# A change to a kernel

A Trainium2 kernel in raw Bass. Each change is traced through the code before it is run; then its result is given, and at the end why.

## The inputs

From the reference program:

~~~python
D_MODEL = 1024
BATCH = 1
SEQ = 1024
DEPTH = 2
GRID_W = 64
CTX_LEN = 256
EPS = 1e-6
NEG = -1e30
Q_BLOCK = 128
ROPE_DIM = 64
ROPE_THETA = 10000.0
A_HEADS = 8
A_KV_HEADS = 2
A_HEAD_DIM = ROPE_DIM
A_WINDOW = 128
B_HEADS = 4
B_HEAD_DIM = ROPE_DIM
C_HEADS = 4
C_Q_RANK = 256
C_KV_RANK = 128
C_NOPE_DIM = 128
C_ROPE_DIM = ROPE_DIM
C_V_DIM = 128
D_HEADS = 8
D_HEAD_DIM = 64
D_WIN_ROWS = 8
D_WIN_COLS = 16
MIX_EVEN = A_HEADS * A_HEAD_DIM + B_HEADS * 2 * B_HEAD_DIM
MIX_ODD = C_HEADS * C_V_DIM + D_HEADS * D_HEAD_DIM
EVEN_SPLITS = (A_HEADS * A_HEAD_DIM, A_KV_HEADS * A_HEAD_DIM, A_KV_HEADS * A_HEAD_DIM, B_HEADS * 2 * B_HEAD_DIM, B_HEADS * 2 * B_HEAD_DIM, B_HEADS * 2 * B_HEAD_DIM, MIX_EVEN)
ODD_SPLITS = (C_Q_RANK, C_KV_RANK, C_ROPE_DIM, D_HEADS * D_HEAD_DIM, D_HEADS * D_HEAD_DIM, D_HEADS * D_HEAD_DIM, MIX_ODD)
IN_EVEN = sum(EVEN_SPLITS)
IN_ODD = sum(ODD_SPLITS)
DEPTH_2 = 1
PLE_DIM = 256
HEAD_DIM = 64
ATTN_WIDTH = D_MODEL // 2
SSM_GROUP = 16
def setup_inputs(seed=0):
    out = dict(first_inputs(seed))
    for name, value in second_inputs(seed + 1).items():
        if name != "x":
            out[name + "_2"] = value
    return out
def setup_inputs(seed=0):
    import zlib
    import numpy as np
    out = dict(_drawn_inputs(seed))
    spreads = {}
    factors = {'ev_norm_g': 8.0,
     'ev_b_ada': 3.395,
     'ev_a_sink': 8.0,
     'ev_b_lambda': 8.0,
     'ev_b_subln_g': 8.0,
     'od_norm_g': 8.0,
     'od_b_ada': 4.978,
     'od_c_q_norm_g': 8.0,
     'od_c_kv_norm_g': 8.0,
     'od_d_rpb': 8.0,
     'final_norm_g': 3.056,
     'mix_norm_2': 8.0,
     'q_norm_2': 8.0,
     'k_norm_2': 8.0,
     'lambda_re_2': 64.0,
     'lambda_im_2': 55.016,
     'log_dt_2': 57.976,
     'b_re_2': 64.0,
     'b_im_2': 64.0,
     'c_re_2': 64.0,
     'c_im_2': 64.0,
     'b_glu_2': 40.836,
     'ple_norm_2': 64.0,
     'p_2': 2.893,
     'w_ple_gate_2': 4.329,
     'w_ple_proj_2': 2.895}
    for name, (base, spread) in spreads.items():
        noise = np.random.default_rng([zlib.crc32(name.encode()), seed]).standard_normal(out[name].shape)
        drawn = base * np.exp(spread * noise) if base else spread * noise
        out[name] = jnp.asarray(drawn.astype(out[name].dtype))
    for name, factor in factors.items():
        out[name] = (out[name] * factor).astype(out[name].dtype)
    return out
~~~

## The kernel

This version passes the check below. Parts that the changes do not touch are left out, as marked.

~~~python
import math
from contextlib import ExitStack
import numpy as np
import concourse.bass as bass
from concourse import mybir
F32 = mybir.dt.float32
ACT = mybir.ActivationFunctionType
ALU = mybir.AluOpType
AX_X = mybir.AxisListType.X
P = 128
D = 1024
KC = D // P
S = 1024
# ... lines 14 to 17 left out
MASKED = -3e30
HD = 64
# ... lines 20 to 26 left out
def shape_constants():
# ... lines 28 to 37 left out
    window = np.where(np.abs(np.arange(384)[None] - P - p) <= 128, 0.0, MASKED)
    delta = p - (np.arange(1024)[None] - 7 * P)
    mult = dilated_multiplicity(delta)
# ... lines 41 to 47 left out
    add = lambda ok: np.where(ok, 0.0, MASKED)
    grid = np.concatenate([add(np.tile(row_ok, (1, 3)) & col_ok), add(row_ok)], 1)
    f32 = lambda a: np.ascontiguousarray(a, dtype=np.float32)
    return {
        "k_ident": np.eye(P, dtype=np.float32),
        "k_select": f32(np.repeat(np.arange(P)[:, None, None] % 32 == np.arange(2)[None, :, None], P, axis=2).reshape(P, 2 * P)),
# ... lines 54 to 57 left out
        "k_mask_window": f32(window),
        "k_mask_dilated": f32(dilated),
        "k_mask_grid": f32(grid),
    }
# ... lines 62 to 80 stand in the diff
        ins.then_inc(self.full, 1)
    def consumed(self, ins, f):
        ins.then_inc(self.drained[self.side[f]], 1)
def build(nc, io, out):
    x, ctx_in = io["x"][0], io["ctx"][0]
    ctx = ExitStack()
    with ctx:
        def sb(name, n, dt=F32):
            return ctx.enter_context(nc.sbuf_tensor(name, [P, n], dt))
        def sem(name):
            return ctx.enter_context(nc.semaphore(name))
        dram = lambda name, shape: nc.dram_tensor(name, shape, F32, kind="Internal").ap()
# ... lines 93 to 113 left out
        RQ = sb("RQ", 16384)
        RW = sb("RW", 2 * 4096)
        RP = sb("RP", 7168)
        RX = sb("RX", 3 * 1024)
        RS = sb("RS", 4 * 512)
# ... lines 119 to 138 left out
        main = Ring(psum, [0, 1, 2, 3, 4], sem("main_full"), {"act": sem("main_read_act"), "dve": sem("main_read_dve"), "context": sem("main_context_read")})
        turn = Ring(psum, [5, 6], sem("turn_full"), {"act": sem("turn_read_act"), "dve": sem("turn_read_dve")})
# ... lines 141 to 153 left out
        s_w = [sem(f"weights{i}_loaded") for i in range(6)]
# ... lines 155 to 165 left out
        s_stage = sem("stage_ready")
# ... lines 167 to 172 left out
        s_table = sem("bias_tables_step")
        s_tables = sem("bias_tables_ready")
        s_sink = sem("sink_columns_ready")
        s_pexp = sem("pair_probabilities_ready")
# ... lines 177 to 182 stand in the diff
        s_scaled = sem("columns_scaled")
        s_rload = [sem(f"inverses{i}_loaded") for i in range(2)]
        s_inverse = {kind: sem(f"{kind}_sums_inverted") for kind in ACROSS}
        s_inverses = {kind: sem(f"{kind}_inverses_stored") for kind in ACROSS}
# ... lines 187 to 254 left out
        weights = []
        slot_weights = [[] for _ in range(6)]
        def new_weights(src, k, ncols, slot=None):
# ... lines 258 to 266 left out
        def w_buf(n):
            w = weights[n]
            o, home = (w["slot"] % 2 * 4096, RW) if w["slot"] < 2 else ((w["slot"] - 2) * 4096, RQ)
            return home[:, o:o + w["k"] * w["c"]].rearrange("p (k c) -> p k c", k=w["k"])
        def wait_weights(eng, n):
            eng.wait_ge(s_w[weights[n]["slot"]], 16 * weights[n]["loads"] * (weights[n]["nth"] + 1))
# ... lines 273 to 276 left out
        def plan_ada_chunk(a):
            j = len(a["w"]) + (0 if a["part"] == "cols" else 4)
            step = {"n": None, "fill": None, "turned": []}
            if len(a["w"]) < a["chunks"]:
                first = a["layer"] == 0 and a["part"] == "cols"
# ... lines 282 to 297 left out
        def plan_groups(tiles, gain, modulated, by_columns=False):
# ... lines 299 to 301 left out
                g = {"tiles": tiles[at:at + n], "first": xn_count[0] + at, "after": None, "gain": gain, "mod": modulated,
                     "j": 1 if tiles[at] >= NT else 0, "by_columns": by_columns, "fills": [None] * KC, "planned": 0, "side": None}
# ... lines 304 to 321 left out
            r = {"kind": "norm", "tiles": [{"t": t, "x": new_x(), "rq": new_rms(), "xn": xn_count[0] + i}
                                           for i, t in enumerate(tiles)], "groups": gs, "jobs": jobs}
# ... lines 324 to 328 left out
        def plan_proj(src, k, ncols, kind, tiles, dst, side="dve", turns=0, lhs=None, gain=None, y=None, turned_by=None,
                      back=False, hooks=None, jobs={}, needs={}):
            n = new_weights(src, k, ncols)
            r = {"kind": kind, "w": n, "dst": dst, "turns": turns, "lhs": lhs or "h", "gain": gain, "y": y, "tiles": [],
                 "back": back}
# ... lines 334 to 347 left out
                r["tiles"].append(j)
# ... lines 349 to 371 left out
        def plan_crossed(srcs, dsts, columns, rows_at, first_at):
            ws = [new_weights(src, KC, 512) for src in srcs]
            r = {"kind": "crossed", "w": ws, "dst": dsts, "context": [], "quads": [], "columns": [], "rows": [], "first_at": first_at}
            for b in range(4):
                r["context"].append(main.new("dve" if b % 2 else "act"))
            for g in range(2):
                r["columns"].append(new_columns(hT3[:, :, 512 * g:512 * g + 512], columns[g]))
            for i, n in enumerate(ws):
                for b in range(2):
                    block = [w_buf(n)[:, :, 256 * b + P * j:256 * b + P * j + P] for j in range(2)]
                    view = rows_at[2 * i + b].rearrange("p (i k t) -> p i k t", i=4, k=4)
                    r["rows"].append(new_rows(None, *block, [view[:, j] for j in range(4)]))
                for g in range(2):
                    for b in range(2):
                        q = new_quad(r["columns"][g], r["rows"][2 * i + b])
                        q["to"] = [dsts[i][:, 2 * b + j, 512 * g:512 * g + 512] for j in range(2)]
# ... lines 388 to 394 stand in the diff
            r = {"kind": kind, "w": n, "dst": dst, "turns": turns, "lhs": "h", "gain": gain, "y": y, "tiles": [], "back": back,
                 "plain": [], "seven": [], "slab": new_slab(n, pieces), "first_at": first_at}
            def tile(t):
                return {"t": t, "m": None, "hook": None, "jobs": [], "needs": None}
            def number_turn(j):
                if turns:
                    j["f"] = turn.new(turned_by or ("act" if j["t"] % 2 else "dve"))
                    j["st"] = new_stage(j["f"])
            if kind == "gate":
                first = len(y_free)
# ... lines 405 to 411 stand in the diff
            for t in tiles[plain::2]:
                a, b = tile(t), tile(t + 1)
                at = 2048 * (row_pairs[0] % 2)
                view = sums_at[:, at:at + 2048].rearrange("p (i k t) -> p i k t", i=4, k=4)
                q = new_quad(r["slab"], new_rows(hT3, t, t + 1, [view[:, i] for i in range(4)]))
                q["a"], q["b"] = a, b
                for j in (b, a) if kind == "qknorm" else ():
                    j["rq"] = new_rms()
                number_turn(b)
                number_turn(a)
                r["seven"].append(q)
                r["tiles"] += [a, b]
            if kind == "gate":
                y_free[first:] = [(s_stage, j["st"] + 1) for j in r["tiles"]]
            return r
        y_free = []
        gated_count, scaled_count = [0], [0]
        def plan_across(src, dst, columns, sums_at, first_at, y, inverse, context, back, ahead=()):
# ... lines 430 to 465 left out
        def plan_direct(src, k, blocks, ntok, dst, rhs="h"):
            n = new_weights(src, k, src.shape[2])
            r = {"kind": "direct", "w": n, "dst": dst, "rhs": rhs, "fills": []}
            for b, c0 in enumerate(blocks):
                for t0 in range(0, ntok, 512):
                    m = main.new("act" if len(r["fills"]) % 2 else "dve")
                    r["fills"].append({"m": m, "b": b, "c0": c0, "t0": t0, "n": min(512, ntok - t0)})
                    weights[n]["last"] = m
            return r
        block_count = [0]
# ... lines 476 to 481 stand in the diff
                if u["first"]:
                    block_count[0] += 1
                u["block"] = block_count[0] - 1
# ... lines 485 to 495 left out
                cuts = list(range(len(tiles) % 4 if kind == "diff" else 0, len(tiles), 4))
# ... lines 497 to 546 left out
            if kind == "diff":
                steps = [(b, kk) for b in range(3) for kk in range(KC)]
                spare, context, done = {}, [], 0
# ... lines 550 to 564 left out
                for at in range(len(pairs)):
                    number_unit(at + 2)
                    ask(pairs[at], at, 6)
                    if at in spare and spare[at][0][1] == 0:
                        context.append(main.new("context"))
                assert not todo
                return {"kind": kind, "pairs": pairs, "scale": scale, "asides": list(asides), "spare": spare, "context": context}
            number_scores(pairs[0])
            for at, u in enumerate(pairs):
# ... lines 574 to 578 left out
                    nxt = pairs[at + 1]
                    number_scores(nxt)
                    ask(nxt, at, 4 if kind in HALVES else 6)
                if kind in ACROSS:
# ... lines 583 to 588 stand in the diff
                    if at >= 2 and kind not in ACROSS:
                        pairs[at - 2]["back"] = main.new("dve")
            if kind in HALVES and kind not in ACROSS:
# ... lines 592 to 598 stand in the diff
            gs = plan_groups(tiles, gain, modulated, kind == "gated")
            for g in gs[1:] if kind == "gated" else ():
                g["side"] = "act"
            r = {"kind": kind, "w": ws, "yT": yT, "src": src, "dst": dst, "tiles": [], "groups": gs, "gated_here": False,
# ... lines 603 to 605 left out
                r["tiles"].append({"t": t, "m": [None, None], "x": new_x(), "xn": xn_count[0] + i, "rq": None, "rq2": None, "at": i,
                                   "turned": None})
            def turn_later(i):
                r["tiles"][i]["turned"] = turn.new("act")
            r["embedded"], r["later"] = {}, {}
            if kind == "plain":
# ... lines 612 to 616 left out
                pair = {"at": p, "tiles": r["tiles"][2 * p:2 * p + 2], "quads": [None, None]}
                r["pairs_out"].append(pair)
                for name in ("rq", "rq2") if kind == "final" else ("rq",):
                    for j in pair["tiles"]:
# ... lines 621 to 626 left out
                        for i, j in enumerate(pair["tiles"]):
# ... lines 628 to 640 left out
        stages = []
        with_ctx, tokens = list(range(NTC)), list(range(NT))
        ada_w = io["ev_w_ada"][0]
        even_cols, even_rows = plan_ada(ada_w, 0, "cols", True), plan_ada(ada_w, 0, "rows", True)
# ... lines 645 to 660 left out
            r["tiles"] = [{"t": t, "m": main.new("dve"), "hook": None, "jobs": jobs.get(t, []), "now": now.get(t, []),
                           "needs": {4: gs[1], 8: gs[2]}.get(t)} for t in tiles]
            for j in r["tiles"]:
# ... lines 664 to 666 left out
                    r["tiles"][i]["f"] = turn.new("act")
                    r["tiles"][i]["st"] = new_stage(r["tiles"][i]["f"])
                if j["t"] >= 4:
                    number_turns(j["jobs"])
            weights[n]["last"] = r["tiles"][-1]["m"]
# ... lines 672 to 680 left out
        def short_first(k0, w):
            cuts = [0] + list(range(w % 512, w + 1, 512))
            return [{"at": a, "k0": k0 + a, "w": b - a, "add": None} for a, b in zip(cuts, cuts[1:]) if b > a]
        def banded_pieces(t, mask):
# ... lines 685 to 687 left out
            tiles = (list(range(lo, hi)) if t < NT else []) + list(range(NT, NTC))
            return local + [{"at": at, "k0": S, "w": L, "add": None}], tiles
        pairs = []
        for t in with_ctx:
            for hp in range(4):
                pieces, tiles = banded_pieces(t, lambda t, lo, hi: mask_window[:, (lo - t + 1) * P:(hi - t + 1) * P])
                pairs.append({"t": t, "hp": hp, "first": hp == 0, "last": hp == 3, "pieces": pieces, "key_tiles": tiles,
# ... lines 695 to 706 stand in the diff
            for h in range(4):
                pairs.append({"t": t, "hp": h, "first": h == 0, "last": h == 3, "pieces": short_first(k0, S + L - k0),
                              "key_tiles": list(range(k0 // P, NTC)),
                              "qk": [[(qbT[b:b + 64, h, t * P:(t + 1) * P], kbT[b:b + 64, h, :]) for b in (0, 64)]],
                              "v": vb, "vc": [128 * h], "y": 128 * h, "to": y_even[t * P:(t + 1) * P, 512:1024]})
        att_diff = plan_pairs("diff", pairs, HD ** -0.5, [odd_cols])
        stages.append(att_diff)
        yT = q_view(0, 8, 1280)
        at = lambda home, *cs: [home[:, c:c + 1024] for c in cs]
        columns = [at(RQ, 10240, 11264, 12288, 13312), at(RQ, 14336, 15360) + at(RX, 0, 1024)]
        gate_homes = RP[:, 2048:6144], RP[:, 6144:6400]
        stages.append(plan_across(kview(we[:, 2304:2816]), yT[:, 0:4, :], columns, *gate_homes, y_window, inverse_window, True, False,
                                  att_diff["context"]))
        att_diff["next"] = stages[-1]
# ... lines 721 to 750 left out
        pairs = []
# ... lines 752 to 776 left out
        pairs = []
# ... lines 778 to 787 left out
        at = lambda home, *cs: [home[:, c:c + 1024] for c in cs]
# ... lines 789 to 803 left out
        stages += [prep,
# ... lines 805 to 808 left out
                   ] + [plan_seven(kind, kview(w2[:, c:c + 512]), ts, dst_j, 0, homes[j % 2], RP[:, 0:4096], YR[:, 0:256],
                                   gain=gain, turned_by="act")
# ... lines 811 to 816 left out
        pairs = []
# ... lines 818 to 873 left out
        ple = {"kind": "ple", "w": [], "tiles": [], "pairs_ple": [], "slabs": [], "order": []}
# ... lines 875 to 879 left out
        ple["tiles"] = [{"t": t, "x": new_x(), "fg": [None, None], "fp": [None, None], "jobs": [[], []]} for t in tokens]
        for p in range(4):
            pair = {"at": p, "tiles": ple["tiles"][2 * p:2 * p + 2], "quads": [None, None]}
# ... lines 883 to 887 left out
                    for i, j in enumerate(pair["tiles"]):
# ... lines 889 to 896 left out
                        pair["tiles"][i]["fp"][c] = main.new("dve")
# ... lines 898 to 902 left out
        for i, st in enumerate(stages):
# ... lines 904 to 911 left out
            if i < out_even["tiles"][0]["x"]:
# ... lines 913 to 916 left out
        def wait_x(eng, i):
            eng.wait_ge(s_x[i % 4], 16 * (i // 4 + 1))
# ... lines 919 to 922 left out
        def first_column(kind, t):
            return 256 if kind == "latent_in" and t >= NT else 0
# ... lines 925 to 951 left out
                    for j in s["tiles"]:
# ... lines 953 to 966 left out
        last_norm = all_stages[1]["tiles"][-1]["xn"]
# ... lines 968 to 980 left out
            v = RP[:, at:at + P * len(ch["tiles"])].rearrange("p (i q) -> p i q", q=P)
# ... lines 982 to 1000 left out
            t0, n = g["tiles"][0] * P, len(g["tiles"]) * P
# ... lines 1002 to 1007 left out
        def wait_turns_free(eng, f):
            turn.wait_full(eng, f)
# ... lines 1010 to 1046 left out
        def _(sp):
            row = lambda ap, n: ap.rearrange("(a n) -> a n", a=1).broadcast_to([P, n])
            for n in range(n_weights):
                w = weights[n]
                if w["before"] is not None:
                    (early if w["before"] in even_cols["w"] else main).wait_full(sp, weights[w["before"]]["last"])
# ... lines 1053 to 1059 left out
                if n == even_cols["w"][1]:
                    sp.dma_start(w_buf(f)[:, 0:4, :], weights[f]["src"][:, 0:4, :]).then_inc(s_half, 16)
                if n == even_cols["w"][3]:
                    sp.dma_start(w_buf(f)[:, 4:KC, :], weights[f]["src"][:, 4:KC, :]).then_inc(s_w[weights[f]["slot"]], 16)
                if n in even_cols["w"]:
                    for i in range(2):
                        sp.dma_start(w_buf(n)[:, :, 256 * i:256 * i + 256], w["src"][:, :, i, :]).then_inc(s_w[w["slot"]], 16)
                elif n != f:
                    sp.dma_start(w_buf(n), w["src"]).then_inc(s_w[w["slot"]], 16)
# ... lines 1069 to 1073 left out
                j = ple["tiles"][i]
# ... lines 1075 to 1078 left out
                sp.wait_ge(s_final[r], 32 * len(range(r, len(ple["tiles"]), 4)))
        @block.gpsimd
        def _(gp):
# ... lines 1082 to 1087 left out
            def store_x(j, dst):
                s = j["x"] % 4
                gp.dma_start(dst, x_slot(j["x"])).then_inc(s_xs[s], 16)
# ... lines 1091 to 1095 left out
                    turn.wait_full(gp, out_mix["tiles"][i - 3]["turned"])
# ... lines 1097 to 1119 left out
            for si, st in enumerate(stages):
                k = st["kind"]
                if k == "norm":
                    for j in st["tiles"]:
# ... lines 1124 to 1140 left out
                elif k == "ssm_prep":
                    turn.wait_drained(gp, prep["wt"][-1])
                    gp.dma_start(end_weights, RP[:, 0:4096]).then_inc(s_kept[0], 16)
                    gp.wait_ge(s_ca, 1)
                    gp.dma_start(out_weights[0], RQ[:, 8192:10496]).then_inc(s_kept[1], 16)
                    gp.dma_start(out_weights[1], RP[:, 4096:6400]).then_inc(s_kept[1], 16)
# ... lines 1147 to 1149 left out
                    for i in [q["rows"]["after"] for q in dilated_queries["seven"][:2]]:
                        gp.dma_start(rotations[:, 2048 * i:2048 * i + 2048], RP[:, 2048 * i:2048 * i + 2048]).then_inc(s_kept[3 + i], 16)
                elif k in PAIRS:
# ... lines 1153 to 1156 left out
                        gp.wait_ge(s_xn, out_odd["tiles"][-1]["xn"] + 1)
# ... lines 1158 to 1166 left out
                    def build_tables(hp):
# ... lines 1168 to 1170 left out
                        gp.wait_ge(s_table, table_step(gp.tensor_scalar(rpb_rows, rpb_rows, HD ** 0.5, None, ALU.mult)))
# ... lines 1172 to 1189 left out
                        gp.tensor_scalar(slots[:, 2 * (u["at"] % 3):2 * (u["at"] % 3) + 2, u["w"]],
                                         sink[:, 2 * u["hp"]:2 * u["hp"] + 2], 1.0, None, ALU.mult).then_inc(s_sink, 1)
# ... lines 1192 to 1204 left out
                    for at in range(len(ps) + late):
# ... lines 1206 to 1214 left out
                        if k in HALVES and k not in ACROSS:
                            main.wait_drained(gp, u["back"])
# ... lines 1217 to 1255 left out
                    for j in st["tiles"]:
# ... lines 1257 to 1281 left out
                    ts = st["tiles"]
# ... lines 1283 to 1297 left out
                elif k == "ssm":
# ... lines 1299 to 1304 left out
                    gp.memset(RP[:, 0:4096], 0.0).then_inc(s_loc0, 1)
# ... lines 1306 to 1356 left out
                    load_y_and_gate(out_mix["tiles"][0])
                    gp.dma_start(p_nat, io["p_2"][0, 0].rearrange("(t p) c -> p t c", p=P)).then_inc(s_p, 16)
                    store_gate(st["gates"][12])
                    for j in out_mix["tiles"][1:3]:
# ... lines 1361 to 1365 left out
                    ts = st["tiles"]
                    for i, j in enumerate(ts):
                        if i < 4:
                            gp.wait_ge(s_xn, out_mix["tiles"][4 + i]["xn"] + 1)
# ... lines 1370 to 1373 left out
        def _(pe):
            def lhs_of(kind, t, k):
                if kind == "h":
                    return hT3[:, k, t * P:(t + 1) * P]
                if kind == "h8":
                    return hT3[:, k, t:S:8]
                return (cqT if kind == "cq" else ckvT)[:, k, t * P:(t + 1) * P]
# ... lines 1381 to 1383 left out
            def turn_groups(jobs):
                for g, k in jobs:
                    if k == 0:
                        pe.wait_ge(s_xn, g["first"] + len(g["tiles"]))
                    f = g["fills"][k]
                    turn.wait_free(pe, f)
                    for i in range(len(g["tiles"])):
# ... lines 1391 to 1436 left out
                    last = pe.transpose(turn.bank(f)[:, b * P:(b + 1) * P], y_tile(j["at"])[:, P * b:P * b + P], ident[:, :])
# ... lines 1438 to 1539 left out
                for j in st["tiles"][:4]:
# ... lines 1541 to 1545 left out
                    for j in st["tiles"][:2]:
# ... lines 1547 to 1550 left out
                    for j in st["tiles"][2:4]:
# ... lines 1552 to 1556 left out
                for j in st["tiles"]:
# ... lines 1558 to 1569 left out
                        turn_stage(st, st["tiles"][i])
# ... lines 1571 to 1578 left out
            for si, st in enumerate(stages):
# ... lines 1580 to 1584 left out
                    unturned = (st, st["tiles"][-1])
# ... lines 1586 to 1589 left out
                    ts = st["tiles"]
# ... lines 1591 to 1609 left out
                                    for j in pair["tiles"]:
# ... lines 1611 to 1618 left out
                                for i, j in enumerate(pair["tiles"]):
# ... lines 1620 to 1625 left out
                            for i, j in enumerate(pair["tiles"]):
# ... lines 1627 to 1677 left out
                elif k == "direct":
# ... lines 1679 to 1682 left out
                    for e in st["fills"]:
                        main.wait_free(pe, e["m"])
                        kn = weights[n]["k"]
                        for kk in range(kn):
                            last = pe.matmul(main.bank(e["m"])[:, 0:e["n"]], w_buf(n)[:, kk, e["c0"]:e["c0"] + P],
                                             src[:, kk, e["t0"]:e["t0"] + e["n"]], start=kk == 0, stop=kk == kn - 1)
                        main.written(last)
# ... lines 1690 to 1694 left out
                elif k in PROJ:
                    settle()
                    n = st["w"]
                    wait_weights(pe, n)
                    for j in st["plain"] if "seven" in st else st["tiles"]:
# ... lines 1700 to 1719 stand in the diff
                            turn_stage(*unturned)
                        unturned = (st, j) if st["turns"] else None
                        turn_groups(j["jobs"])
                    if k == "latent_in":
                        pending.append((turn, st["tiles"][-3]["f"]))
                        continue
                    if "seven" in st:
                        to_turn = [None, unturned] if unturned is not None else carried
                        unturned = None
                        for p in st["seven"]:
# ... lines 1730 to 1752 left out
                        fs = [(main, st["tiles"][-1]["m"])]
# ... lines 1754 to 1757 left out
                elif k in PAIRS:
# ... lines 1759 to 1783 left out
                            for i, (lane, at, _) in enumerate(ch["tiles"]):
# ... lines 1785 to 1788 left out
                                    if i == len(ch["tiles"]) - 1:
# ... lines 1790 to 1792 left out
                        for i, (lane, at, _) in enumerate(ch["tiles"]):
# ... lines 1794 to 1796 left out
                    def pair_values(u, chunks):
# ... lines 1798 to 1800 left out
                        for ch in u["turns"][chunks]:
                            for f in ch.get("halves", [ch["f"]]):
                                ch["ring"].wait_drained(pe, f)
                            for i, (lane, at, kt) in enumerate(ch["tiles"]):
# ... lines 1805 to 1811 left out
                                first, final = at == 0, at == n_last * P
# ... lines 1813 to 1819 left out
                    def turn_back(u):
                        pe.wait_ge(s_ot, u["g"] + 1)
                        main.wait_free(pe, u["back"])
                        main.written(pe.transpose(main.bank(u["back"])[:, 0:P], pair_out(u["g"]), ident[:, :]))
                    if k == "diff":
                        for u in ps[:2]:
                            scores(u, u["pieces"])
                        for i, u in enumerate(ps):
# ... lines 1828 to 1836 left out
                            for b, kk in st["spare"].get(u["at"], ()):
# ... lines 1838 to 1843 left out
                                if kk == 0:
                                    main.written(last)
                                elif kk == KC - 1:
# ... lines 1847 to 1850 left out
                    if k in HALVES:
                        for i, u in enumerate(ps):
                            for nxt in ps[i + 1:i + 2]:
                                scores(nxt, nxt["pieces"])
                            if i:
                                pair_values(ps[i - 1], slice(None))
                            for nxt in ps[i + 1:i + 2]:
                                if nxt["aside"]:
# ... lines 1859 to 1864 stand in the diff
                            pair_values(ps[-1], slice(None))
                            pe.wait_ge(s_inverse[k], 1)
                            main.wait_free(pe, st["inverses"])
                            n = sums_of(st).shape[1]
                            main.written(pe.transpose(main.bank(st["inverses"])[0:n, 0:P], sums_of(st), ident[:, :]))
# ... lines 1870 to 1957 left out
                    turn_product(out_mix["tiles"][0])
                    gate_job()
                    turn_product(out_mix["tiles"][1])
# ... lines 1961 to 1977 left out
                                for j in pair["tiles"][::-1]:
# ... lines 1979 to 2153 left out
        def _(dve):
# ... lines 2155 to 2168 left out
            def drained(ring, ins, f):
                sig(ins, ring.drained[ring.side[f]])
# ... lines 2171 to 2192 left out
            def rope(ps, heads, st_out, t, f=None):
# ... lines 2194 to 2222 left out
            def turned(st, j):
                turn.wait_full(dve, j["f"])
                dst = st["dst"]
# ... lines 2226 to 2397 left out
            def out_pairs(st, product):
                plain, ts_ = st["gated_here"], st["tiles"]
# ... lines 2400 to 2523 left out
            for si, st in enumerate(stages):
# ... lines 2525 to 2557 left out
                elif k == "crossed":
                    main.wait_full(dve, st["context"][0])
# ... lines 2560 to 2564 left out
                    for b in (1, 3):
                        f = st["context"][b]
                        main.wait_full(dve, f)
                        drained(main, dve.tensor_copy(st["dst"][1][:, b, S:S + L], main.bank(f)[:, 0:L]), f)
# ... lines 2569 to 2577 left out
                elif k == "across":
# ... lines 2579 to 2591 left out
                    for i, q in enumerate(st["quads"]):
# ... lines 2593 to 2617 left out
                        if i == 0:
                            for n, e in enumerate(st["context_loads"]):
                                for b in (2 * n, 2 * n + 1):
                                    if b < st["ahead"]:
                                        dve.wait_ge(s_context_gate, b + 1)
                                    else:
                                        main.wait_drained(dve, st["context"][b])
# ... lines 2625 to 2633 left out
                elif k == "direct":
                    for e in st["fills"]:
                        if main.side[e["m"]] == "dve":
                            main.wait_full(dve, e["m"])
                            drained(main, dve.tensor_copy(st["dst"][:, e["b"], e["t0"]:e["t0"] + e["n"]],
# ... lines 2639 to 2658 left out
                elif k in PROJ:
                    if k == "latent_in":
                        dve.wait_ge(s_rope, 32)
                    for j in st["plain"] if "seven" in st else st["tiles"]:
                        f, t = j["m"], j["t"]
                        def first_sums():
                            main.wait_full(dve, f)
                            if j is st["plain"][0]:
                                for i in range(3):
                                    combined_weights(st["slab"], i)
                                combined_rows(st["seven"][0]["rows"])
                            else:
                                combined_weights(st["slab"], 3)
                        if "seven" in st and (k != "rope" or j is st["plain"][1]):
# ... lines 2673 to 2675 left out
                            continue
                        so = stage_slot(j["st"])
                        if k == "gate":
                            main.wait_drained(dve, f)
# ... lines 2680 to 2685 stand in the diff
                            if k == "rope" or k == "rope_part":
                                n = 512 if k == "rope" else 256
                                if t < NT:
                                    last = rope(bank[:, 0:n], n // 64, so[:, 0:n], t, f)
# ... lines 2690 to 2693 left out
                            elif k == "kv_window":
                                kd = so[:, 0:256].rearrange("p (v d c) -> p v d c", v=2, d=2)
                                if t < NT:
                                    step(rope(bank[:, 0:128], 2, so[:, 256:384], t))
                                else:
                                    step(dve.tensor_copy(so[:, 256:384], bank[:, 0:128]))
                                drained(main, dve.tensor_copy(st["dst"][1][:, t, :], bank[:, 128:256]), f)
# ... lines 2701 to 2703 left out
                            elif k == "latent_in":
                                rs = j["rq"] % 8
                                c0 = first_column(k, t)
# ... lines 2707 to 2748 left out
                    if k == "ssm_in":
                        first = stages[si + 1]
# ... lines 2751 to 2760 left out
                elif k in PAIRS:
                    ps = st["pairs"]
                    scale = st["scale"]
# ... lines 2764 to 2799 left out
                    def turned_chunks(u, chunks):
                        for ch in chunks:
# ... lines 2802 to 2810 left out
                            if k == "latent":
# ... lines 2812 to 2816 left out
                                drained(ring, dve.tensor_copy(ch["home"].rearrange("p (i q) -> p i q", q=P)[:, :, HD:P], src), f)
# ... lines 2818 to 2825 left out
                    def divide(u):
# ... lines 2827 to 2831 left out
                        if u["at"] >= 3:
                            if k in HALVES:
                                main.wait_drained(dve, ps[u["at"] - 3]["back"])
# ... lines 2835 to 2843 left out
                    def pair_y(u):
# ... lines 2845 to 2853 left out
                        main.wait_full(dve, u["back"])
                        o = pair_block(st, u["block"])[:, u["y"]:u["y"] + P].rearrange("p (l c) -> p l c", l=2)
                        r = recips[:, u["at"] % 3, :].unsqueeze(2).broadcast_to([P, 2, HD])
                        drained(main, tt(o, main.bank(u["back"])[:, 0:P].rearrange("p (l c) -> p l c", l=2), r, ALU.mult), u["back"])
# ... lines 2858 to 2956 left out
        def _(act):
# ... lines 2958 to 2963 left out
            def inverse_rms(rq, n0, n1, scale=1.0):
                step(fn(rstd[:, rq % 8, n0:n1], ssq[:, rq % 8, n0:n1], ACT.Ln, bias=epsc, scale=scale))
                fn(rstd[:, rq % 8, n0:n1], rstd[:, rq % 8, n0:n1], ACT.Exp, scale=-0.5).then_inc(s_rstd, 1)
# ... lines 2967 to 2988 left out
            def turned(st, j):
                k, dst, t, f = st["kind"], st["dst"], j["t"], j["f"]
# ... lines 2991 to 3073 left out
            for si, st in enumerate(stages):
# ... lines 3075 to 3107 left out
                elif k in ("gated", "final", "plain"):
# ... lines 3109 to 3121 left out
                    def out_rows(pair):
                        for name in ("rq", "rq2") if k == "final" else ("rq",):
                            for j in pair["tiles"]:
                                first = k == "final" and name == "rq"
                                counts[first] += 1
                                act.wait_ge(s_sq2 if first else s_res, counts[first])
# ... lines 3128 to 3149 left out
                elif k == "across":
                    for b, f in enumerate(st["context"]):
                        if b < st["ahead"]:
                            main.wait_drained(act, f)
                            fn(st["dst"][:, b, S:S + L], context_ahead(b), ACT.Silu).then_inc(s_context_gate, 1)
# ... lines 3155 to 3229 left out
                elif k in PAIRS:
                    ps = st["pairs"]
                    def exponential(u, lane):
# ... lines 3233 to 3240 left out
                        total = sums[:, at, lane:lane + 1]
                        if k in ACROSS:
                            col = (2 * u["hp"] + lane) * (NTC if k == "window" else NT) + u["t"]
                            total = sums_of(st)[:, col:col + 1]
                        fn(pr, pr, ACT.Exp, bias=mins[:, at, lane, n - 1:n], scale=-1.0, accum_out=total).then_inc(s_pexp, 1)
# ... lines 3246 to 3286 left out
                    def pair_outputs(u):
# ... lines 3288 to 3296 left out
                        if k == "diff":
                            n = 4 * u["t"] + u["hp"]
                            square = fn(temp[:, P * u["hp"]:P * u["hp"] + P], bank_o[:, 0:P], ACT.Square,
                                        scale=recips[:, u["at"] % 3, 0:1], accum_out=diff_norm[:, n:n + 1])
                            if u is ps[-1]:
                                step(square)
                            fn(pair_block(st, u["block"])[:, u["y"]:u["y"] + P], bank_o[:, 0:P], ACT.Copy,
                               scale=recips[:, u["at"] % 3, 0:1]).then_inc(s_ot, 1)
                            return
                        if u["at"] >= 2:
                            main.wait_full(act, ps[u["at"] - 2]["back"])
                        fn(pair_out(u["g"]), bank_o[:, 0:P], ACT.Copy).then_inc(s_ot, 1)
                    if k == "diff":
# ... lines 3310 to 3321 left out
                        fn(diff_norm, diff_norm, ACT.Exp, scale=-0.5).then_inc(s_rstd, 1)
# ... lines 3323 to 3419 left out
~~~

## The check

Each version is built for the chip and then run in the instruction-level simulator with its race detector on. The run must end, and the outputs must be finite and agree with the reference within bounds. A version can fail by a data race, a semaphore race, a deadlock, NaN or inf, wrong values, a read of memory that it has not written, or a refusal by the build. The simulator fills memory that was never written with NaN and refuses most reads of bytes that still belong to an earlier tile.

## Change 1, to the kernel above

~~~diff
--- before.py
+++ after.py
@@ -62,19 +62,32 @@
 class Ring:
     def __init__(self, tensor, banks, full, drained):
         self.tensor, self.banks, self.full, self.drained = tensor, banks, full, drained
-        self.side, self.count, self.total = [], [], {side: 0 for side in drained}
+        self.side, self.count, self.nth, self.total, self.held = [], [], [], {side: 0 for side in drained}, None
     def new(self, side):
+        while self.held is not None and len(self.side) % len(self.banks) == self.held % len(self.banks):
+            self.side.append(None)
+            self.count.append(None)
+            self.nth.append(self.nth[-1])
         self.total[side] += 1
         self.side.append(side)
         self.count.append(self.total[side])
+        self.nth.append(self.nth[-1] + 1 if self.nth else 1)
         return len(self.side) - 1
+    def hold(self, side):
+        self.held = self.new(side)
+        return self.held
+    def release(self):
+        self.held = None
     def bank(self, f):
         return self.tensor[:, self.banks[f % len(self.banks)], :]
     def wait_free(self, eng, f):
-        if f >= len(self.banks):
-            self.wait_drained(eng, f - len(self.banks))
+        f -= len(self.banks)
+        while f >= 0 and self.side[f] is None:
+            f -= len(self.banks)
+        if f >= 0:
+            self.wait_drained(eng, f)
     def wait_full(self, eng, f):
-        eng.wait_ge(self.full, f + 1)
+        eng.wait_ge(self.full, self.nth[f])
     def wait_drained(self, eng, f):
         eng.wait_ge(self.drained[self.side[f]], self.count[f])
     def written(self, ins):
@@ -177,6 +190,7 @@
         s_chunk = sem("pair_values_chunk_summed")
         s_context_gate = sem("context_gate_silu_ready")
         s_context_sum = sem("context_gate_summed")
+        s_plain_sum = sem("first_query_tile_summed")
         s_ot = sem("pair_outputs_copied")
         s_rec = sem("pair_reciprocals_ready")
         s_gated = sem("columns_gated")
@@ -388,7 +402,7 @@
                         weights[n]["last"] = q["p3"]
                         r["quads"].append(q)
             return r
-        def plan_seven(kind, src, tiles, dst, plain, pieces, sums_at, first_at, y=None, gain=None, back=False, turned_by=None):
+        def plan_seven(kind, src, tiles, dst, plain, pieces, sums_at, first_at, y=None, gain=None, back=False, turned_by=None, first=None):
             n = new_weights(src, KC, 512)
             turns = 0 if kind == "copy" else 4
             side = "dve" if kind == "rope" else "act"
@@ -405,7 +419,8 @@
                 y_free.extend([None] * len(tiles))
             for t in tiles[:plain]:
                 j = tile(t)
-                j["m"] = main.new(side)
+                j["first"] = first is not None and t == tiles[0]
+                j["m"] = first if j["first"] else main.new(side)
                 number_turn(j)
                 r["plain"].append(j)
                 r["tiles"].append(j)
@@ -476,6 +491,7 @@
         pair_count, chunk_count = [0], [0]
         def plan_pairs(kind, pairs, scale, asides=()):
             todo = list(asides)
+            beside = None
             for at, u in enumerate(pairs):
                 u["at"], u["g"] = at, pair_count[0]
                 pair_count[0] += 1
@@ -583,6 +599,8 @@
                     for ch in u["turns"][:-1]:
                         ch["halves"] = [main.new("act"), main.new("dve")]
                         ch["f"] = ch["halves"][1]
+                    if kind == "window" and at == len(pairs) - KC:
+                        beside = main.hold("context")
                 elif kind in HALVES:
                     for c, ch in enumerate(u["turns"][2:]):
                         ch["f"] = main.new("dve" if c else "act")
@@ -592,7 +610,8 @@
                 for u in pairs[-2:]:
                     u["back"] = main.new("dve")
             assert not todo
-            return {"kind": kind, "pairs": pairs, "scale": scale, "asides": list(asides),
+            main.release()
+            return {"kind": kind, "pairs": pairs, "scale": scale, "asides": list(asides), "beside": beside,
                     "inverses": main.new("act") if kind in ACROSS else None}
         def plan_out_pairs(w_out, tiles, yT, src, dst, kind, gain, modulated, schedule, pieces, sums_at):
             ws = [new_weights(kview(w_out[:, 512 * j:512 * j + 512]), KC, 512) for j in range(2)]
@@ -695,12 +714,14 @@
                               "qk": [[(qaT[64 * a:64 * a + 64, hp, t * P:(t + 1) * P], kaT[64 * a:64 * a + 64, hp // 2, :])
                                       for a in range(2)]],
                               "v": va, "vc": [64 * (hp // 2)] * 2, "y": 128 * hp, "to": y_window[:, :, t * P:(t + 1) * P]})
-        stages.append(plan_pairs("window", pairs, HD ** -0.5, [even_rows]))
+        att_window = plan_pairs("window", pairs, HD ** -0.5, [even_rows])
+        stages.append(att_window)
         qbT, kbT, vb = q_view(0, 4, 1280), q_view(5120, 4, 1280), q_view(10240, 10, 512)
         homes = [[RX[:, 1024 * i:1024 * i + 1024] for i in range(3)], [RP[:, 4096 + 1024 * i:5120 + 1024 * i] for i in range(3)]]
         stages += [plan_seven(kind, kview(we[:, 768 + 512 * j:1280 + 512 * j]), with_ctx, dst_j, (2, 0, 0)[j], homes[j % 2],
-                              RP[:, 0:4096], RQ[:, 15360:15616], turned_by="act")
+                              RP[:, 0:4096], RQ[:, 15360:15616], turned_by="act", first=att_window["beside"] if kind == "rope" and j == 0 else None)
                    for j, (kind, dst_j) in enumerate((("rope", qbT), ("rope", kbT), ("copy", vb)))]
+        att_window["next"] = next(r for r in stages if r["kind"] == "rope" and "seven" in r)
         pairs = []
         for t in with_ctx:
             k0 = 0 if t < NT else S
@@ -1700,20 +1721,21 @@
                         f = j["m"]
                         if j["needs"]:
                             wait_group(j["needs"])
-                        main.wait_free(pe, f)
-                        kn = weights[n]["k"]
-                        for kk in range(kn):
-                            w = w_buf(n)[:, kk, :]
-                            if k == "rope_part":
-                                w = w.rearrange("p (h c) -> p h c", h=4)[:, :, 128:192]
-                            elif st["lhs"] == "ckv":
-                                w = w.rearrange("p (h c) -> p h c", h=4)[:, :, 128:256]
-                            c0 = first_column(k, j["t"])
-                            w = w[:, c0:] if c0 else w
-                            nc_ = int(np.prod(w.shape[1:]))
-                            last = pe.matmul(main.bank(f)[:, c0:c0 + nc_], lhs_of(st["lhs"], j["t"], kk), w,
-                                             start=kk == 0, stop=kk == kn - 1)
-                        main.written(last)
+                        if not j.get("first"):
+                            main.wait_free(pe, f)
+                            kn = weights[n]["k"]
+                            for kk in range(kn):
+                                w = w_buf(n)[:, kk, :]
+                                if k == "rope_part":
+                                    w = w.rearrange("p (h c) -> p h c", h=4)[:, :, 128:192]
+                                elif st["lhs"] == "ckv":
+                                    w = w.rearrange("p (h c) -> p h c", h=4)[:, :, 128:256]
+                                c0 = first_column(k, j["t"])
+                                w = w[:, c0:] if c0 else w
+                                nc_ = int(np.prod(w.shape[1:]))
+                                last = pe.matmul(main.bank(f)[:, c0:c0 + nc_], lhs_of(st["lhs"], j["t"], kk), w,
+                                                 start=kk == 0, stop=kk == kn - 1)
+                            main.written(last)
                         if j["hook"]:
                             ssm_hook(j["hook"])
                         if unturned is not None:
@@ -1859,6 +1881,17 @@
                                     modulation(*nxt["aside"])
                             for ch in u["turns"]:
                                 turn_chunk(u, ch)
+                            kk = i - len(ps) + KC
+                            if st["beside"] is not None and kk >= 0:
+                                n, f = st["next"]["w"], st["beside"]
+                                if kk == 0:
+                                    wait_weights(pe, n)
+                                    main.wait_free(pe, f)
+                                last = pe.matmul(main.bank(f), lhs_of("h", 0, kk), w_buf(n)[:, kk, :], start=kk == 0, stop=kk == KC - 1)
+                                if kk == 0:
+                                    main.written(last)
+                                elif kk == KC - 1:
+                                    last.then_inc(s_plain_sum, 1)
                             if i >= 2 and k not in ACROSS:
                                 turn_back(ps[i - 2])
                         if k in ACROSS:
@@ -2680,6 +2713,8 @@
                             gated_y(st, j, y_g[0])
                             y_g[0] += 1
                         else:
+                            if j.get("first"):
+                                dve.wait_ge(s_plain_sum, 1)
                             main.wait_full(dve, f)
                             stage_free(j["st"])
                             bank = main.bank(f)
~~~

### Trace

1. Hunks, in the diff's order.
- `Ring`: adds `nth` and `held`. `new` skips the held bank with `None` entries, `wait_free` walks back over `None`, and `wait_full` waits for `nth[f]`. This touches the PSUM banks and the full/drained semaphores of every ring, among them banks 0 to 4 (`main`) and 5 and 6 (`turn`).
- `s_plain_sum`: a new semaphore.
- `plan_seven`: a `first` argument; tile 0 may take a given fill.
- `plan_pairs`: `beside`, a hold at `len(pairs) - KC`, a release before `inverses`.
- Stage list: keeps `att_window`, passes `beside`, sets `next`.
- PE projection: skips the sum of the tile marked `first`.
- PE window loop: one matmul per pair for the last 8 pairs.
- DVE projection: waits on `s_plain_sum`.

2. Ring arithmetic. Before any hold, `nth` grows by one per fill, so `nth[f] == f + 1` and `wait_full` is unchanged. Take a held fill at index 100 with `nth` 101. Fills 101 to 104 get 102 to 105. The next `new` finds `105 % 5 == 100 % 5`, appends a `None` with `nth` 105, and gives index 106 `nth` 106. The semaphore still counts only written fills. The first skip always has an `nth[-1]`, because the held fill precedes it. `hold` calls `new` while `held` is None, so it does not skip itself. The arithmetic closes.

3. Does `wait_free` protect the held bank after release? For index 110, `110 - 5 = 105` is None, then 100 is found, with side `"context"` and its count. PE then waits for the held fill's drain. For 106, `106 - 5 = 101` is an ordinary fill. Every bank waits for its true last tenant. This closes on `while f >= 0 and self.side[f] is None`.

4. Is the held fill numbered in PE's write order? The window has 10 tiles by 4 head pairs, so 40 pairs, and the hold is at `at == 32`. The plan for 32 runs `number_scores(nxt)`, `ask`, the `halves` of unit 32, then the hold. PE at `i = 32` runs the scores of 33, the values of 31, asides, `turn_chunk(u, ch)` for 32, then `kk = 32 - 40 + 8 = 0`. The orders agree. `main.written(last)` fires at `kk == 0`, once, matching one `nth`. At `i = 33` the scores of 34 follow, numbered later. At `i = 39`, `kk = 7` and `last.then_inc(s_plain_sum, 1)` fires once. Lines 574 to 578 are left out.

5. The full count is raised after one matmul of eight. Can a reader take a partial sum? The DVE reader has `dve.wait_ge(s_plain_sum, 1)` ahead of `main.wait_full(dve, f)`, and the increment sits on the eighth matmul. The Trainium skill's PSUM page says that an increment attached to the producing engine instruction fires on completion, and that matmuls complete in program order. Readers of later fills are served by those fills' own counts. The partial read closes.

6. Do interleaved groups disturb the accumulation? Between `kk` 0 and 7, scores and transposes run with their own start flags. The PSUM page puts the clearing of `has_written` at the bank containing the output, by the quadrants written. The held bank is skipped by `new` until release, and the `turn` ring has other banks. All eight matmuls target `main.bank(f)`, 512 fp32 wide, one bank. The sum stays intact.

7. Does removing one bank stall the scores? Four banks stay in rotation for pairs 34 to 39. The last 8 pairs belong to tiles 8 and 9, whose `key_tiles` are the two context tiles, so each lane has at most two groups of keys, and they make a single chunk; `u["turns"][:-1]` is then empty and no halves are numbered on `main`. Score banks are drained by other engines whatever PE does next. No cycle appears here.

8. Can `inverses` land on the held bank and lock? `main.release()` runs before `main.new("act")`, so if the fills after the hold are a multiple of 4, index `held + 5m` is taken. PE's `main.wait_free(pe, st["inverses"])` then waits for the DVE drain of query tile 0 in the next stage. That drain needs `s_plain_sum` (already raised at `i = 39`), the full count (already reached), the stage slot and the window's DVE work. The `inverses` fill has side `"act"`, so ACT reads it, and the reciprocal behind `s_inverse` comes before the transpose. DVE can leave the window and drain tile 0 without that transpose, unless a left-out DVE line waits for it. For `rope`, the printed call of `first_sums` ahead of the drain is tied to `st["plain"][1]`, not tile 0. The printed lines show a delay, not a cycle.

9. Which weights and left operand does the early sum use? `st["next"]["w"]` is the first stage with kind `rope` and `"seven"`, found after the new stages are appended; `first` goes to `j == 0`, the `qbT` projection, with `plain` 2. Tile 0 comes first in `with_ctx`, so `lhs_of("h", 0, kk)` is right, and `w_buf(n)[:, kk, :]` has 512 columns, as in the removed path. `wait_weights(pe, n)` guards the load. `hT` is still read by the remaining projection. Could the load wait for something after the window? SP's `before` wait names an earlier weight's last fill; lines 1053 to 1059 and the slot choice are left out, so this remains a residual risk.

10. The skipped projection block held `main.wait_free(pe, f)` and `main.written(last)`; both moved to `kk == 0`. `wait_weights` remains at the stage's start. Keys: `j.get("first")` tolerates other planners' tiles. `st["beside"]` is read in the `HALVES` loop, whose planner returns that key. `diff` returns another dictionary, but has its own loop and no `back` numbers, so it cannot use this one.

11. Semaphore `main_context_read`: the held fill takes count 1, raised by DVE through `ring.drained[ring.side[f]]`. Later `diff` fills take counts 2 onward. Could a wait for 1 be met by a later drain? The `diff` context sums are written by PE after it has passed the bank reuse waiting for 1, so their drains follow that increment. The `dve` totals lose one fill consistently, since counts are assigned in `new`.

12. Weighing: no certain fault appears. The riskiest new access is DVE's read of the bank whose full count rises after one matmul, closed by `dve.wait_ge(s_plain_sum, 1)`. What remains is a hang through unseen load waits or an unseen DVE wait on the inverses. The forecast is a pass.

Verdict before the run: it passes the check (chance of passing: 75 in 100).

### Result

The version failed with a data race.

~~~text
RaceCondition: Single-core race (core 0)
READ(RS) without proper synchronization with prior op WRITE(RS) which is Activation instruction #996, but this READ is only synchronized with Activation instructions through #995.
Prior Instruction I-23772 : ACT Activation wait:S[turn_full]>=298 out=[dt.float32@RS_set+1024:[[2048, 128], [1, 512]]] in=[dt.float32@psum_set:[[4096, 128], [1, 512]], 0, 1, 0] func=ActivationFunctionType.Silu  update:S[main_read_dve]++1
Current Instruction I-19054 : DVE TensorTensor wait:S[y_stage0_loaded]>=96 out=[dt.float32@RS_set+1024:[[2048, 128], [1, 512]]] in=[dt.float32@RS_set+1024:[[2048, 128], [1, 512]], dt.float32@RP_set:[[7168, 128], [1, 512]]] op=AluOpType.mult  update:S[stage_ready]++1
~~~

## Trying a fix

The ACT Silu writes `RS` and raises `main_read_dve`; the DVE multiply reads the same `RS` bytes without being ordered after it, so this is `gated_y`. Yet a plain gate fill from `plan_seven` has side `"act"`. The change's parameter `first` shares its name with the existing local `first = len(y_free)`. For kind `gate` that local overwrites the default `None`, so `first is not None` holds at `tiles[0]` and `j["m"]` becomes a list length. That integer names an old fill, evidently a `dve` one. PE skips the tile's sum, and `main.wait_drained(dve, f)` asks for a count reached long before. The faulty line is the signature with `first=None`. The repair must keep the handed fill apart from the y offset. Renaming the parameter at its four uses does so and leaves `y_free[first:]` alone.

~~~diff
--- before.py
+++ after.py
@@ -403,5 +403,5 @@
                         r["quads"].append(q)
             return r
-        def plan_seven(kind, src, tiles, dst, plain, pieces, sums_at, first_at, y=None, gain=None, back=False, turned_by=None, first=None):
+        def plan_seven(kind, src, tiles, dst, plain, pieces, sums_at, first_at, y=None, gain=None, back=False, turned_by=None, beside=None):
             n = new_weights(src, KC, 512)
             turns = 0 if kind == "copy" else 4
@@ -420,6 +420,6 @@
             for t in tiles[:plain]:
                 j = tile(t)
-                j["first"] = first is not None and t == tiles[0]
-                j["m"] = first if j["first"] else main.new(side)
+                j["first"] = beside is not None and t == tiles[0]
+                j["m"] = beside if j["first"] else main.new(side)
                 number_turn(j)
                 r["plain"].append(j)
@@ -720,5 +720,5 @@
         homes = [[RX[:, 1024 * i:1024 * i + 1024] for i in range(3)], [RP[:, 4096 + 1024 * i:5120 + 1024 * i] for i in range(3)]]
         stages += [plan_seven(kind, kview(we[:, 768 + 512 * j:1280 + 512 * j]), with_ctx, dst_j, (2, 0, 0)[j], homes[j % 2],
-                              RP[:, 0:4096], RQ[:, 15360:15616], turned_by="act", first=att_window["beside"] if kind == "rope" and j == 0 else None)
+                              RP[:, 0:4096], RQ[:, 15360:15616], turned_by="act", beside=att_window["beside"] if kind == "rope" and j == 0 else None)
                    for j, (kind, dst_j) in enumerate((("rope", qbT), ("rope", kbT), ("copy", vb)))]
         att_window["next"] = next(r for r in stages if r["kind"] == "rope" and "seven" in r)
~~~

Only the rope stage for `qbT` now receives a fill. Gate tiles again call `main.new(side)`, so PE issues their sum and DVE waits for the right `main_read_act` count. The `y_free` offset is unchanged. The restored gate fill shifts later ring numbers by one, which `new` handles consistently. The failing read comes in a gate stage that follows the held fill's stages, so those probably ran; a later fault in unreached stages remains possible. A pass is likely. Chance of passing: 86 in 100.

The patched version passed the check.

The run confirms the cause: only the name changed, and the race is gone. The patch cures the fault and gives up nothing of the change, neither the held bank nor the early sum of query tile 0. It was not run on a chip. The forecast's placing of the failing gate stage after the stages of the held fill rests on a call that is left out. The printed code offers one other place to mend: renaming the local in `first = len(y_free)` and `y_free[first:]` would also keep the two values apart. That was not run.

## Why change 1 failed

A Python function has one local per name. A parameter's default `None` is gone once the body assigns that name, so a later `is not None` no longer tells whether the caller passed a fill. The rule is from the code. Before the change the tile loop read no `first`, and each plain tile took its own fill from `main.new(side)`.

A chip would be harmed (not run): the skill pages say engines synchronise only through semaphores, and the gate's product is never computed on any schedule.

The trace in hindsight. Step 9 stopped too early. Its "`first` goes to `j == 0`, the `qbT` projection" is true of the argument that the caller passes, but not of the value that the tile loop reads in a gate call. Step 10 left the same gap: "`j.get("first")` tolerates other planners' tiles" checks that the key may be absent, not which tiles have it true. No step looked for another assignment to `first` in the body of `plan_seven`, although the printed kernel shows it under `if kind == "gate":`, ahead of the tile loop that the diff changes. The gate call with its `plain` count is not printed, but the overwriting is.

Step 10 also treated the removed block as moved to `kk == 0`. That holds only for the query tile; for the gate tile it vanishes. Step 5's "Readers of later fills are served by those fills' own counts" is false for the gate tile, which has no fill of its own. Step 11's "consistently" is false too: the gate tile's Silu raises `main_read_dve` once more than the fills that `new` counted for that side. Step 12's "no certain fault appears" falls with it. The held-bank arithmetic of steps 2 and 3 is kept in the patched version.

To carry over. When a change adds a parameter to a function, search the whole body for an assignment to that name before each read, and follow every kind of call through it, not only the call that passes the argument.
